# A change to a kernel

A Trainium2 kernel in Tile for eight cores. Each change is traced through the code before it is run; then its result is given, and at the end why.

## The inputs

From the reference program:

~~~python
D_MODEL = 1024
BATCH = 1
SEQ = 1024
DEPTH = 2
CTX_LEN = 256
GRID_W = 64
ROPE_BASE = 10000.0
Q_BLOCK = 128
EPS = 1e-6
D_MIX = D_MODEL
SSD_WIDTH = D_MIX // 2
SSD_HEAD_DIM = 64
SSD_HEADS = SSD_WIDTH // SSD_HEAD_DIM
SSD_GROUPS = 2
SSD_STATE = 128
SSD_CHUNK = 128
CONV_K = 5
XBC_DIM = SSD_WIDTH + 2 * SSD_GROUPS * SSD_STATE
GQA_WIDTH = D_MIX // 4
GQA_HEAD_DIM = 64
GQA_HEADS = GQA_WIDTH // GQA_HEAD_DIM
GQA_KV_HEADS = GQA_HEADS // 2
DIFF_WIDTH = D_MIX // 4
DIFF_V_DIM = 64
DIFF_HEADS = DIFF_WIDTH // DIFF_V_DIM
DIFF_QK_DIM = DIFF_V_DIM // 2
IN_SPLITS = (
    ("xbc", XBC_DIM), ("z", SSD_WIDTH), ("dt", 2 * SSD_HEADS),
    ("gq", GQA_HEADS * GQA_HEAD_DIM), ("gk", GQA_KV_HEADS * GQA_HEAD_DIM),
    ("gv", GQA_KV_HEADS * GQA_HEAD_DIM), ("gg", GQA_WIDTH),
    ("dq", 2 * DIFF_HEADS * DIFF_QK_DIM), ("dk", 2 * DIFF_HEADS * DIFF_QK_DIM),
    ("dv", DIFF_HEADS * DIFF_V_DIM), ("dg", DIFF_WIDTH),
)
IN_COLS = sum(s for _, s in IN_SPLITS)
~~~

The reference program's inputs, by name, type and shape, before any split over the cores:

~~~text
x: bfloat16 [1, 1024, 1024]
c: bfloat16 [1, 1024]
ctx: bfloat16 [1, 256, 1024]
c_ctx: bfloat16 [1024]
w_mod: bfloat16 [2, 1024, 3072]
b_mod: bfloat16 [2, 3072]
g_pre: bfloat16 [2, 1024]
g_post: bfloat16 [2, 1024]
w_in: bfloat16 [2, 1024, 3344]
conv_w: bfloat16 [2, 5, 1024]
conv_b: bfloat16 [2, 1024]
a_log_fwd: bfloat16 [2, 8]
a_log_bwd: bfloat16 [2, 8]
dt_bias_fwd: bfloat16 [2, 8]
dt_bias_bwd: bfloat16 [2, 8]
d_skip: bfloat16 [2, 8]
ssd_norm_g: bfloat16 [2, 512]
q_norm_g: bfloat16 [2, 64]
k_norm_g: bfloat16 [2, 64]
diff_lambda: bfloat16 [2, 4, 32]
diff_norm_g: bfloat16 [2, 64]
w_out: bfloat16 [2, 1024, 1024]
~~~

## The kernel

This version passes the check below. Parts that the changes do not touch are left out, as marked.

~~~python
import contextlib
import heapq
import itertools
import numpy as np
from concourse import mybir
import concourse.bass as bass
F32 = mybir.dt.float32
F16 = mybir.dt.float16
BF = mybir.dt.bfloat16
AF = mybir.ActivationFunctionType
OP = mybir.AluOpType
AX = mybir.AxisListType
G8 = [list(range(8))]
EPS = 1e-6
SIZES = {'wx': 17408, 'wzg': 17408, 'kr2': 12288, 'diag': 10240, 'wqd': 9216, 'wv': 6912, 'vr': 6240, 'u32': 5120, 'kr1': 5120, 'r2': 4096, 'big1': 4096, 'big2': 4096, 'Gl': 4096, 'xbcT': 2688, 'rt1e': 2048, 'rt2e': 2048, 'u32b': 2048, 'ysb': 2048, 'th_a': 2048, 'th_b': 2048, 'convt': 1968, 'rt1k': 1024, 'sqq': 1024, 'qnq': 1024, 'xs0': 1024, 'xs1': 1024, 'dql': 1024, 'g32t': 512, 'cwb': 80}
ESZ = {F32: 4, F16: 2, BF: 2}
ISAP = bass.AP
class Lazy:
    def __init__(self, tile, proto, chain=()):
        self.tile, self.proto, self.chain = tile, proto, chain
    def _do(self, name, *a, **k):
        return Lazy(self.tile, getattr(self.proto, name)(*a, **k), self.chain + ((name, a, k),))
    def __getitem__(self, key):
        return self._do("__getitem__", key)
    def rearrange(self, *a, **k):
        return self._do("rearrange", *a, **k)
# ... lines 27 to 31 left out
    def shape(self):
        return self.proto.shape
    def resolve(self):
        ap = self.tile.view()
        for name, a, k in self.chain:
            ap = getattr(ap, name)(*a, **k)
        return ap
class Dyn:
    def __init__(self, cls, shape, dt):
        self.cls, self.shape, self.dt, self.slot, self.left, self.uid = cls, shape, dt, None, 0, ("dyn", id(self))
        self.idx = len(cls.keep)
        cls.keep.append(self)
    def view(self, slot=None):
        ap = self.cls.phys[self.slot if slot is None else slot][:, :]
# ... lines 46 to 48 left out
class DynClass:
    def __init__(self, phys, window, whole):
        self.phys, self.free, self.keep, self.first, self.window, self.whole = phys, list(range(len(phys))), [], 0, window, whole
    def admits(self, d):
        while self.first < len(self.keep) and self.keep[self.first].slot is not None:
            self.first += 1
        return len(self.free) > 0 and (d.idx - self.first) <= self.window[min(len(self.free), len(self.window)) - 1]
    def tile(self, shape, dt):
        d = Dyn(self, shape, dt)
        return Lazy(d, d.view(0))
def shaped(ap, shape):
    n = int(np.prod(shape[1:]))
    ap = ap[0:shape[0], 0:n]
    if len(shape) > 2:
        nm = "abcde"[:len(shape) - 1]
        ap = ap.rearrange("p (%s) -> p %s" % (" ".join(nm), " ".join(nm)), **{c: int(v) for c, v in zip(nm, shape[1:])})
    return ap
def is_ap(x):
    return isinstance(x, (Lazy, ISAP))
def box(x):
    ap = x.proto if isinstance(x, Lazy) else x
    key = x.tile.uid if isinstance(x, Lazy) else ap.name
    if isinstance(x, Lazy) and x.tile.cls.whole:
        return key, 0, 128, 0, 2048
    sp = str(ap.space)
    if ("SB" not in sp and "PSUM" not in sp) or ap.regs_read():
# ... lines 75 to 77 left out
    p0 = ap.start_partition()
    ext = sum((n - 1) * s for s, n in ap.ap[1:]) + 1
    es = ESZ[ap.dtype]
    return key, p0, p0 + ap.ap[0][1], off * es, (off + ext) * es
def nfree(x):
    ap = x.proto if isinstance(x, Lazy) else x
    return int(np.prod([int(v) for v in ap.shape[1:]]))
class Op:
    __slots__ = ("eng", "fn", "reads", "writes", "dur", "lat", "nbytes", "deps", "succ", "prio", "nd", "start", "end", "avail", "seq", "dyns", "hold", "ln", "back", "coll", "arrive")
class Proxy:
    def __init__(self, rec, eng, real):
        self.rec, self.eng, self.real = rec, eng, real
    def __getattr__(self, name):
        def call(*a, **k):
            self.rec.call(self.eng, self.real, name, a, k)
        return call
def cost(eng, name, a, k):
    aps = [x for x in list(a) + list(k.values()) if is_ap(x)]
    n = max(nfree(x) for x in aps)
    if eng == "PE":
        out = a[0]
        c = nfree(out)
        f = 8 if any((x.proto if isinstance(x, Lazy) else x).dtype == F32 for x in aps[1:]) else 1
        return max(c, 64) * f / 1600.0 * (0.35 if "tile_position" in k else 1.0)
    if eng == "DVE":
        fast = name in ("tensor_tensor", "tensor_copy", "tensor_scalar") and all((x.proto if isinstance(x, Lazy) else x).dtype != F32 and "PSUM" not in str((x.proto if isinstance(x, Lazy) else x).space) for x in aps)
        copy = name in ("tensor_copy", "tensor_scalar") and not any("PSUM" in str((x.proto if isinstance(x, Lazy) else x).space) for x in aps)
        return 0.07 + n / (1900.0 if fast or copy else 960.0)
    if eng == "ACT":
        return 0.12 + n / 1400.0 + (0.12 if is_ap(k.get("scale")) else 0.0)
    d = 0.1 + n / (1050.0 if name in ("affine_select", "memset") else 570.0)
    if OP.pow in a:
        d += 0.35
    return d
class Rec:
    def __init__(self):
        self.ops = []
        self.hist = {}
        self.last = {}
        self.lastcoll = None
        self.classes = []
        self.ticks = 0
    def add(self, eng, fn, reads, writes, dur, lat, nbytes=0):
        o = Op()
        o.eng, o.fn, o.dur, o.lat, o.nbytes = eng, fn, dur, lat, nbytes
        o.seq = len(self.ops)
        o.deps, o.succ, o.hold, o.ln, o.back, o.coll, o.arrive = set(), [], None, 0, 0.0, 0, None
        o.dyns = []
        for x in list(reads) + list(writes):
            if isinstance(x, Lazy) and x.tile not in o.dyns:
                o.dyns.append(x.tile)
        for x, wr in [(x, False) for x in reads] + [(x, True) for x in writes]:
            key, p0, p1, b0, b1 = box(x)
            hs = self.hist.setdefault(key, [])
            keepl = []
            for h in hs:
                (q0, q1, c0, c1, hw, hop) = h
                if hop is o:
                    keepl.append(h)
                    continue
                if (wr or hw) and q0 < p1 and p0 < q1 and c0 < b1 and b0 < c1:
                    o.deps.add(hop)
                    if wr and p0 <= q0 and q1 <= p1 and b0 <= c0 and c1 <= b1 and not isinstance(x, Lazy):
                        continue
                elif isinstance(x, Lazy) and eng == "PE" and hop.eng == "PE" and wr and hw:
                    o.deps.add(hop)
                keepl.append(h)
            keepl.append((p0, p1, b0, b1, wr, o))
            self.hist[key] = keepl
        if eng == "SP":
            p = self.last.get(eng)
            if p is not None and p not in o.deps:
                o.deps.add(p)
                o.hold = p
            self.last[eng] = o
        self.ops.append(o)
        return o
    def call(self, eng, real, name, a, k):
        writes = [a[0] if a and is_ap(a[0]) else k["out"]]
        if k.get("accum_out") is not None:
            writes.append(k["accum_out"])
        reads = [x for x in list(a[1:]) + [v for kk, v in k.items() if kk not in ("out", "accum_out")] if is_ap(x)]
        def fn():
            rs = lambda x: x.resolve() if isinstance(x, Lazy) else x
            getattr(real, name)(*[rs(x) for x in a], **{kk: rs(v) for kk, v in k.items()})
        if name == "dma_start":
            out = k["out"]
            ap = out.proto if isinstance(out, Lazy) else out
            nb = int(np.prod([int(v) for v in ap.shape])) * ESZ[ap.dtype]
            self.add(eng, fn, reads, writes, {"SP": 0.38, "ACT": 0.4, "POOL": 0.5}[eng], 0.0, nb)
        else:
            o = self.add(eng, fn, reads, writes, cost(eng, name, a, k), 0.2 if eng in ("PE", "ACT") else 0.08)
            if eng == "ACT":
                o.ln = 2 if AF.Ln in a else 1 if (AF.Exp in a or AF.Tanh in a) else 0
    def wait(self, d, s):
        if s.arrive is not None and s.arrive[0] is d:
            return s.arrive[1]
        if s.hold is d or (s.eng == d.eng and not d.nbytes):
            return 0.0
        return d.lat if not d.nbytes else 2.1 + d.nbytes / 350e3
    def backward(self, key):
        engs = ["POOL", "PE", "DVE", "ACT", "SP"]
        ready = {e: [] for e in engs}
        free = {e: 0.0 for e in engs}
        ev = []
        for o in self.ops:
            o.nd = len(o.succ)
            if o.nd == 0:
                heapq.heappush(ev, (o.lat if not o.nbytes else 2.1 + o.nbytes / 350e3, -o.seq, o))
        t, done, n = 0.0, 0, len(self.ops)
        while done < n:
            while ev and ev[0][0] <= t + 1e-9:
                _, _, o = heapq.heappop(ev)
                if o is not None:
                    heapq.heappush(ready[o.eng], (-key[o.seq], -o.seq, o))
            progress = False
            for e in engs:
                if free[e] > t + 1e-9 or not ready[e]:
                    continue
                _, _, o = heapq.heappop(ready[e])
                o.prio = t + o.dur
                free[e] = t + o.dur
                done += 1
                progress = True
                for d in o.deps:
                    d.nd -= 1
                    d.back = max(d.back, o.prio + self.wait(d, o))
                    if d.nd == 0:
                        heapq.heappush(ev, (d.back, -d.seq, d))
                self.ticks += 1
                heapq.heappush(ev, (free[e], self.ticks, None))
            if not progress:
                t = max(t, ev[0][0])
    def schedule(self):
        ops = self.ops
        for o in ops:
            for d in o.deps:
                d.succ.append(o)
        for o in reversed(ops):
            o.prio = o.dur + max([s.prio + self.wait(o, s) for s in o.succ], default=o.lat)
        best = None
        for it in range(8):
            order = self.forward()
            span = max(o.end for o in order)
            if best is None or span < best[0]:
                best = (span, order, [d.slot for c in self.classes for d in c.keep])
            key = {o.seq: o.end for o in order}
            for o in ops:
                o.back = 0.0
            self.backward(key)
        for d, slot in zip([d for c in self.classes for d in c.keep], best[2]):
            d.slot = slot
        return best[1]
    def forward(self):
        ops = self.ops
        for c in self.classes:
            c.first, c.free = 0, list(range(len(c.phys)))
            for d in c.keep:
                d.slot, d.left = None, 0
        for o in ops:
            o.nd = len(o.deps)
            for d in o.dyns:
                d.left += 1
        engs = ["POOL", "PE", "DVE", "ACT", "SP"]
        ready = {e: [] for e in engs}
        pend = {e: [] for e in engs}
        free = {e: 0.0 for e in engs}
        dmaq = 0.0
        table = 0
        sticky = None
        ncoll = 0
        ev = []
        tie = itertools.count()
        for o in ops:
            if o.nd == 0:
                heapq.heappush(ready[o.eng], (-o.prio, o.seq, o))
        t = 0.0
        order = []
        times = [0.0]
        done = 0
        n = len(ops)
        rel = []
        while done < n:
            while ev and ev[0][0] <= t + 1e-9:
                _, _, kind, o = heapq.heappop(ev)
                if kind == 0:
                    heapq.heappush(ready[o.eng], (-o.prio, o.seq, o))
                elif kind == 1:
                    o.cls.free.append(o.slot)
            progress = False
            for e in engs:
                if free[e] > t + 1e-9 or not ready[e]:
                    continue
                skipped = []
                pick = None
                if e == "PE" and sticky is not None:
                    nxt = [it for it in ready[e] if it[2].dyns and it[2].dyns[-1] is sticky]
                    if nxt:
                        it = min(nxt)
                        if it[0] - min(ready[e])[0] < 8.0:
                            ready[e].remove(it)
                            heapq.heapify(ready[e])
                            pick = it[2]
                while pick is None and ready[e]:
                    it = heapq.heappop(ready[e])
                    o = it[2]
                    need = [d for d in o.dyns if d.slot is None]
                    if all(d.cls.admits(d) for d in need) and not (o.coll and ncoll):
                        pick = o
                        break
                    skipped.append(it)
                for it in skipped:
                    heapq.heappush(ready[e], it)
                if pick is None:
                    continue
                o = pick
                if e == "PE":
                    sticky = o.dyns[-1]
                for d in o.dyns:
                    if d.slot is None:
                        d.slot = d.cls.free.pop(0)
                o.start = t
                o.end = t + o.dur
                if o.ln and o.ln != table:
                    o.end += 1.3
                    table = o.ln
# ... lines 304 to 310 stand in the diff
                    dmaq = st + o.nbytes / 350e3
                    o.avail = dmaq + 1.2
                else:
                    o.avail = o.end + o.lat
                if o.arrive is not None:
                    ncoll -= 1
                order.append(o)
                done += 1
                progress = True
                for d in o.dyns:
                    d.left -= 1
                    if d.left == 0:
                        heapq.heappush(ev, (o.avail, next(tie), 1, d))
                for s in o.succ:
                    s.nd -= 1
                    if s.nd == 0:
                        r = 0.0
                        for d in s.deps:
                            r = max(r, d.avail + s.arrive[1] - 0.4 if s.arrive is not None and s.arrive[0] is d else d.end if s.hold is d or (d.eng == s.eng and not d.nbytes) else d.avail)
                        heapq.heappush(ev, (r, next(tie), 0, s))
                heapq.heappush(ev, (o.end, next(tie), 2, None))
            if not progress:
                if not ev:
                    raise RuntimeError("schedule stuck with %d of %d" % (done, n))
                t = max(t, ev[0][0])
        return order
def input_shard_spec():
    m = ("core_a", "core_b", "hbm")
    return {
        "x": (None, m, None),
        "ctx": (None, m, None),
        "w_mod": (None, None, m),
        "b_mod": (None, m),
    }
def _consts():
# ... lines 346 to 362 left out
        inv = (10000.0 ** (-np.arange(q, dtype=np.float32) / q)).astype(np.float32)
        return np.concatenate([rows[:, None] * inv, cols[:, None] * inv], 1).astype(np.float32)
    ag, ad = ang(64), ang(32)
    rope = np.concatenate([np.cos(ag), np.cos(ag), -np.sin(ag), np.sin(ag), np.cos(ad), np.cos(ad), -np.sin(ad), np.sin(ad)], 1).astype(np.float32)
    jsel = (np.arange(4)[:, None] == j[None, :]).astype(np.float32).astype(np.float16)
    return c16, c32, rope, jsel
def kernel(tc, ins, outs):
    nc = tc.nc
    rec = Rec()
    V, S, P, T, Q = (Proxy(rec, e, x) for e, x in (("DVE", nc.vector), ("ACT", nc.scalar), ("POOL", nc.gpsimd), ("PE", nc.tensor), ("SP", nc.sync)))
    c16n, c32n, ropen, jseln = _consts()
    c16d = nc.inline_tensor(c16n, name="c16tab")
    c32d = nc.inline_tensor(c32n, name="c32tab")
    roped = nc.inline_tensor(ropen, name="ropetab")
    jseld = nc.inline_tensor(jseln, name="jseltab")
    w_in, w_out = ins["w_in"], ins["w_out"]
    st = contextlib.ExitStack()
    with st:
        cpool = st.enter_context(tc.sbuf_pool(name="cp", bufs=1))
        ppool = st.enter_context(tc.psum_pool(name="pp", bufs=1))
        class Static:
            def __init__(self):
                self.phys = {}
            def tile(self, shape, dt, tag=None, name=None):
                key = tag or name
                nb = int(np.prod(shape[1:])) * ESZ[dt]
                if key not in self.phys:
                    w = (max(SIZES.get(key, 0), nb) + 3) // 4
# ... lines 391 to 398 left out
        rec.classes = [pclass, ptclass]
        dp = st.enter_context(tc.tile_pool(name="dp", bufs=1, space=bass.MemoryType.DRAM))
# ... lines 401 to 408 left out
        def xch(*parts):
            st_ = {}
            def send():
                st_["cm"] = tc.collective(replica_groups=G8, shared_outs=[p[0] for p in parts], sems=len(parts))
                c_ = st_["c"] = st_["cm"].__enter__()
                st_["incs"] = [c_.remote_dma_broadcast_einops(p[1][0], p[1][1], remote_sem=sem, **p[2]) for p, sem in zip(parts, c_.sems)]
# ... lines 415 to 421 left out
            o = rec.add("POOL", send, [p[1][1] for p in parts], [p[0] for p in parts], 0.75 + 0.05 * len(parts), 0.0)
            o.coll = len(parts)
            rec.lastcoll = o
            nb = 0
            for i, p in enumerate(parts):
                nb += int(np.prod([int(v) for v in p[0].shape])) * ESZ[p[0].dtype]
                w_ = rec.add("POOL", lambda i=i: wait(i), [], [p[0]], 0.06, 0.05)
                w_.deps.add(o)
                w_.arrive = (o, 1.6 + nb / 360e3)
# ... lines 431 to 433 left out
        Q.dma_start(out=stackB[0:8, :], in_=ins["c"][0, :].rearrange("(a b) -> a b", b=128))
        Q.dma_start(out=stackB[8:16, :], in_=ins["c_ctx"][:].rearrange("(a b) -> a b", b=128))
        c16 = cp.tile([128, c16n.shape[1]], F16, name="c16")
        S.dma_start(out=c16[:, 0:128], in_=c16d[:, 0:128])
        S.dma_start(out=stackB[16:32, :], in_=ins["g_pre"][:, :].rearrange("l (a b) -> (l a) b", b=128))
        S.dma_start(out=stackB[32:38, :], in_=ins["b_mod"][:, :].rearrange("l (a b) -> (l a) b", b=128))
        wmt = cp.tile([128, 2, 8, 384], BF, tag="kr2", name="wmt")
        Q.dma_start(out=wmt[:, 0], in_=ins["w_mod"][0].rearrange("(k p) n -> p k n", p=128))
        xb = cp.tile([128, 1024], BF, tag="r2", name="xb")
        Q.dma_start(out=xb[:], in_=ins["x"][0])
        cb = cp.tile([128, 256], BF, name="cb")
        for j in range(4):
            Q.dma_start(out=cb[32 * j:32 * j + 32, :], in_=ins["ctx"][0, :, 256 * j:256 * j + 256])
        c32 = cp.tile([128, 260], F32, name="c32")
        Q.dma_start(out=c32[:], in_=c32d[:, :])
        def late_loads():
            ro = 0
            for nm, n in (("q_norm_g", 128), ("k_norm_g", 128), ("diff_lambda", 256), ("dt_bias_fwd", 16), ("dt_bias_bwd", 16), ("a_log_fwd", 16), ("a_log_bwd", 16), ("d_skip", 16)):
                src = ins[nm]
                src = src[:, :, :].rearrange("a b c -> (a b c)") if len(src.shape) == 3 else src[:, :].rearrange("a b -> (a b)")
                P.dma_start(out=rowc[0:1, ro:ro + n], in_=src.unsqueeze(0))
                rof[nm] = ro
                ro += n
        def early_loads():
            S.dma_start(out=stackA[0:80, :], in_=ins["conv_w"][:, :, :].rearrange("l k (t b) -> (l k t) b", b=128))
            S.dma_start(out=stackA[80:96, :], in_=ins["conv_b"][:, :].rearrange("l (t b) -> (l t) b", b=128))
            S.dma_start(out=stackA[96:104, :], in_=ins["ssd_norm_g"][:, :].rearrange("l (t b) -> (l t) b", b=128))
            S.dma_start(out=stackA[104:120, :], in_=ins["g_post"][:, :].rearrange("l (t b) -> (l t) b", b=128))
            for b in range(2):
                S.dma_start(out=stackA[120:122, 64 * b:64 * b + 64], in_=ins["diff_norm_g"][:, :])
        rope = cp.tile([128, 192], F32, name="rope")
        rowc = cp.tile([1, 592], BF, name="rowc")
        rof = {}
        stackA = cp.tile([122, 128], BF, name="stackA")
        early_loads()
        late_loads()
        def gate(t, dep):
            P.tensor_copy(t, dep)
            if rec.lastcoll is not None:
                rec.ops[-1].deps.add(rec.lastcoll)
                rec.ops[-1].hold = rec.lastcoll
        def load_w(l, gates, first=False):
            w = {}
            def ld(name, width, pieces, deps):
                t = cp.tile([128, 8 * width + min(width, 512)], BF, tag=name, name=name)
                tv = t[:, 0:8 * width].rearrange("p (k n) -> p k n", k=8)
                if name == "wzg":
                    w["wz"] = (t, tv, width)
                    w["wg"] = (t[:, 512:], tv[:, :, 512:], width)
                for (d0, s0, n), dep in zip(pieces, deps):
                    if dep is not None:
                        gate(tv[0:1, 0, d0:d0 + 1], dep)
                    Q.dma_start(out=tv[:, :, d0:d0 + n], in_=w_in[l, :, s0:s0 + n].rearrange("(k p) n -> p k n", p=128))
                w[name] = (t, tv, width)
            ld("wdt", 16, [(0, 1536, 16)], [None])
            ld("wx", 1024, [(0, 0, 512), (512, 512, 512)], gates[0:2])
            if first:
                Q.dma_start(out=rope[:], in_=roped[bass.ds(pid_sp * 128, 128), :])
# ... lines 492 to 502 stand in the diff
            for a in range(2):
                gate(wo[0:1, 4 * a, 0:1], dep)
                Q.dma_start(out=wo[:, 4 * a:4 * a + 4, :], in_=w_out[l, 512 * a:512 * a + 512, :].rearrange("(k p) n -> p k n", p=128))
            return wo
# ... lines 507 to 514 left out
        P.memset(mhalf[:], -0.5)
        def rstd(out, ss, n, inv, eps, post=None):
            tmp = sb([128, 8], F32, "rs_tmp")
            P.tensor_scalar(tmp[:, 0:n], ss, inv, eps, OP.mult, OP.add)
            P.tensor_tensor(out, tmp[:, 0:n], mhalf[:, 0:n], OP.pow)
            if post is not None:
                P.tensor_scalar(out, out, post, None, OP.mult)
# ... lines 522 to 528 left out
        V.scalar_tensor_tensor(sc_[:], th[:], 1.0, colB[:, 0:16], OP.add, OP.mult)
# ... lines 530 to 534 left out
        def modulate(l):
            ps = psum()
            for t in range(3):
                for k in range(8):
                    T.matmul(ps[:, 4 * t:4 * t + 4], lhsT=wmt[:, l, k, 128 * t:128 * t + 128], rhs=s4[:, k, :], start=(k == 0), stop=(k == 7))
# ... lines 540 to 542 left out
            V.tensor_tensor(ms[:], m1[:, :, 0:2], m1[:, :, 2:4], OP.add)
            V.tensor_tensor(ms[:], ms[:], colB[:, 32 + 3 * l:35 + 3 * l].unsqueeze(2).to_broadcast([128, 3, 2]), OP.add)
            return ms
        def modexch(l, ms):
            ma = cp.tile([128, 8, 6], F32, name="modall%d" % l)
            xch((ma[:], (ma[:], ms[:].rearrange("p t v -> p (t v)")), dict(repeat="R p f -> S p R f")))
            modall.append(ma[:].rearrange("p r (t v) -> p (r t) v", v=2))
        Am, Bm = [], []
        def coef(l):
# ... lines 552 to 555 left out
            V.scalar_tensor_tensor(A[:], mv[:, :, 8:16], 1.0, gp, OP.add, OP.mult)
            V.tensor_copy(B[:], mv[:, :, 0:8])
            Am.append(A)
            Bm.append(B)
# ... lines 560 to 565 left out
        d0 = ms0[0:1, 0, 0:1]
# ... lines 567 to 575 left out
        def load_G(l):
# ... lines 577 to 583 left out
            Q.dma_start(out=gdram[l][:], in_=g32t[:])
            gflat = gdram[l][:].rearrange("(v j) p -> v (j p)", v=2)
            g = cp.tile([128, 1024], F32, tag="Gl", name="Gl%d" % l)
            Gl.append(g)
            Q.dma_start(out=g[:], in_=gflat[0].partition_broadcast(128))
            if l == 0:
                for j in range(4):
                    Q.dma_start(out=Gc[32 * j:32 * j + 32, :], in_=gflat[1, 256 * j:256 * j + 256].partition_broadcast(32))
# ... lines 592 to 613 left out
        def const_prep():
# ... lines 615 to 623 left out
            V.tensor_reduce(rjc[:].rearrange("p a l h -> p (a l) h"), rtm[:].rearrange("p a j h -> p a h j"), AX.X, OP.add)
        def const_prep2():
            for l in range(2):
# ... lines 627 to 637 left out
                V.tensor_reduce(ls[:], lm[:], AX.X, OP.add)
# ... lines 639 to 641 left out
                V.tensor_scalar(lamt[:, l:l + 1], lamt[:, l:l + 1], -lam_init, None, OP.add)
            V.tensor_scalar(nega[:], nega[:], -1.0, None, OP.mult)
            V.tensor_scalar(negac[:], negac[:], -1.0, None, OP.mult)
        def build_diag(l):
            diag = cp.tile([128, 40, 128], BF, tag="diag", name="diag")
            cwb = cp.tile([128, 40], BF, tag="cwb", name="cwb")
            P.tensor_copy(cwb[:], colA[:, 40 * l:40 * l + 40])
            for a in range(0, 40, 20):
                P.affine_select(diag[:, a:a + 20, :], cwb[:, a:a + 20].unsqueeze(2).to_broadcast([128, 20, 128]), pattern=[[0, 20], [-1, 128]], compare_op=OP.is_equal, fill=0.0, base=0, channel_multiplier=1)
            return diag
        def norm1(l):
            junk = sb([128, 1024], F32, "big1")
            ss = sb([128, 2], F32, "ss")
            rs = sb([128, 2], F32, "rs")
            S.activation(junk[:], h[:], AF.Square, accum_out=ss[:, 0:1])
            S.activation(junk[:, 0:256], hc[:], AF.Square, accum_out=ss[:, 1:2])
            rstd(rs[:, 0:1], ss[:, 0:1], 1, 1.0 / 1024, EPS)
# ... lines 659 to 661 left out
            rstd(rs[:, 1:2], ss[:, 1:2], 1, 1.0 / 1024, EPS)
# ... lines 663 to 665 left out
            for c0, n, src, ri in ((0, 512, h[:, 0:512], 0), (512, 512, h[:, 512:1024], 0), (1024, 256, hc[:], 1)):
                S.activation(nhi[:, c0:c0 + n], src, AF.Copy, scale=rs[:, ri:ri + 1])
                V.scalar_tensor_tensor(nlo[:, c0:c0 + n], src, rs[:, ri:ri + 1], nhi[:, c0:c0 + n], OP.mult, OP.subtract)
# ... lines 669 to 672 left out
        def norm2(l, psu):
# ... lines 674 to 676 left out
            for hf in range(2):
                for k in range(4):
                    kk = 4 * hf + k
                    S.activation(uhi[:, kk, 0:128], psu[hf][:, 128 * k:128 * k + 128], AF.Identity, scale=Am[l][:, 0, kk:kk + 1], bias=Bm[l][:, 0, kk:kk + 1])
            pv = psu[2][:, 0:256].rearrange("p (b j t) -> p b j t", b=2, j=4)
            uv = u32[:].rearrange("p (j b) t -> p b j t", b=2)
            for b in range(2):
# ... lines 684 to 686 left out
                V.tensor_tensor(uv[:, b, :, 128:160], uv[:, b, :, 128:160], Bb, OP.add)
            V.tensor_copy(uhi[:, :, 128:160], u32[:, :, 128:160])
            for hf in range(2):
                for k in range(4):
                    kk = 4 * hf + k
# ... lines 692 to 698 stand in the diff
            lam_init = 0.8 - 0.6 * float(np.exp(-0.3 * l))
            if l == 1:
                psu = norm1(l)
            u32, uhi, ulo = norm2(l, psu)
            def proj(ps, off, wn, c0, n, lo):
# ... lines 704 to 725 left out
            for t0 in range(0, 8, 3):
# ... lines 727 to 732 left out
                S.activation(xbcT[:, t0:t0 + nt, 2:130], pv[:, :, 0:128], AF.Copy)
                V.tensor_copy(xbcT[:, t0:t0 + nt, 134:166], pv[:, :, 128:160])
                if t0 < 6:
                    P.tensor_tensor(ulo[:, 4 * (t0 // 3):4 * (t0 // 3) + 4], u32[:, 4 * (t0 // 3):4 * (t0 // 3) + 4], uhi[:, 4 * (t0 // 3):4 * (t0 // 3) + 4], OP.subtract)
            es = sb([128, 8, 8], F16, "es")
# ... lines 738 to 743 stand in the diff
                diag = build_diag(0)
            psdt = psum()
            proj(psdt, 0, "wdt", 0, 16, False)
            t, _, width = w["wdt"]
            for k in range(8):
# ... lines 749 to 752 left out
            V.tensor_tensor(dtv[:, 0:16], psdt[:, 0:16], dtbl[:, l], OP.add)
            V.tensor_tensor(dtv[:, 16:20], psdt[:, 16:20], dtbc[:, l], OP.add)
# ... lines 755 to 758 left out
            def normA(src, n, tg):
                sq = sb([128, n, 64], F32, "sq" + tg)
                S.activation(sq[:], src, AF.Square)
                s6 = sb([128, n], F32, "s6" + tg)
                V.tensor_reduce(s6[:], sq[:], AX.X, OP.add)
# ... lines 764 to 766 left out
            def normB(src, n, r6, gb, tg, E):
                qn = sb([128, n, 64], F32, "qn" + tg)
                V.tensor_tensor(qn[:], src, r6[:].unsqueeze(2).to_broadcast([128, n, 64]), OP.mult)
                E.tensor_tensor(qn[:], qn[:], gb, OP.mult)
                return qn
            def do_rope(E, src, n, d, tab, tg, out=None):
# ... lines 773 to 776 left out
                E.tensor_tensor(t1[:], src, cosb, OP.mult)
                s0 = rope[:, tab + d:tab + d + hd].unsqueeze(1).to_broadcast([128, n, hd])
                s1 = rope[:, tab + d + hd:tab + 2 * d].unsqueeze(1).to_broadcast([128, n, hd])
                E.tensor_tensor(t2[:, :, 0:hd], src[:, :, hd:d], s0, OP.mult)
                E.tensor_tensor(t2[:, :, hd:d], src[:, :, 0:hd], s1, OP.mult)
                E.tensor_tensor(t1[:] if out is None else out, t1[:], t2[:], OP.add)
                return t1
            def augq(E, dst, src, d):
                E.tensor_copy(dst[:, :, 0:d], src)
                E.tensor_tensor(dst[:, :, d + 1:2 * d], src[:, :, 0:d - 1], dst[:, :, 0:d - 1], OP.subtract)
                P.memset(dst[:, :, d:d + 1], 0.0)
            def dupk(dst, d):
                P.tensor_copy(dst[:, :, d + 1:2 * d], dst[:, :, 0:d - 1])
# ... lines 790 to 829 left out
            V.scalar_tensor_tensor(dt[:], dtv[:], 0.0, dta[:], OP.max, OP.add)
# ... lines 831 to 852 left out
            P.tensor_scalar(dt8[:], dt[:], 8.0, None, OP.mult)
            P.tensor_scalar(ecs[:, 0:16], E[:, 16:32], 0.5, None, OP.mult)
            P.tensor_scalar(ecs[:, 16:20], E[:, 52:56], 0.5, None, OP.mult)
            P.tensor_scalar(dsk[:, 0:8], rbc[:, rof["d_skip"] + 8 * l:rof["d_skip"] + 8 * l + 8], 0.5, None, OP.mult)
            P.tensor_scalar(dsk[:, 8:10], rjc[:, RJ["d_skip"], l, :], 0.5, None, OP.mult)
            def intra_rr(nh, dAo, m_u, tg):
                out = []
                for d in range(2):
                    rr = sb([128, nh, 128], F16, "rr%d_%d" % (nh, d))
                    P.tensor_tensor(rr[:], m_u[d].unsqueeze(1).to_broadcast([128, nh, 128]), dA[:, dAo + nh * d:dAo + nh * d + nh].unsqueeze(2).to_broadcast([128, nh, 128]), OP.mult)
                    out.append(rr)
# ... lines 864 to 878 left out
            proj(psv, 0, "wv", 0, 384, False)
            projc(psv, 384, "wv", lambda j: (64 * (j // 2), 128 + 64 * j), 64, False)
# ... lines 881 to 886 left out
            if not last:
                augq(P, qaug[:, 4:5], qnc[:, 0:1], 64)
                augq(P, daq[:, 8:10], qcv[:, 0:2], 32)
# ... lines 890 to 894 left out
            for t in range(2):
                for b in range(4):
                    src = vcd[4 * t + b].rearrange("(j q) (v d) -> q j v d", j=4, v=2)
                    Q.dma_start(out=vctx[32 * b:32 * b + 32, t, 0:2, :], in_=src[:, 0::2, 0, :])
                    Q.dma_start(out=vctx[32 * b:32 * b + 32, t, 2:6, :], in_=src[:, :, 1, :])
            L8 = [intra_L(8, rr8, (GT, LT), d) for d in range(2)]
            def silu2(out, src, n, tag):
# ... lines 902 to 914 left out
            kcx = cp.tile([128, 6, 256], F16, tag="wv", name="kcx")
# ... lines 916 to 969 left out
            def conv(t0):
# ... lines 971 to 980 left out
                V.scalar_tensor_tensor(uc[:, t0:t0 + nt], tt[:, 0:nt], 1.0, pv, OP.add, OP.mult)
            ev = edges[:].rearrange("p r (t e) -> p r t e", e=8)
            left = ev[:, bass.ds(pid_v, 1)].rearrange("p a t e -> p (a t) e")
            right = ev[:, bass.ds(pid_v + 2, 1)].rearrange("p a t e -> p (a t) e")
# ... lines 985 to 1004 left out
            P.tensor_copy(bc4[:].rearrange("p a g r t -> p (a g) r t"), uc[:, 4:8, 132:164].unsqueeze(2).to_broadcast([128, 4, 2, 32]))
# ... lines 1006 to 1032 left out
            def intra_x(nh, xt, dto, dk):
                x3_ = xt.rearrange("p (h d) -> p h d", d=64)
                xdk = sb([128, nh, 64], F16, "xdk%d" % nh)
                P.tensor_tensor(xdk[:], x3_, dk.unsqueeze(2).to_broadcast([128, nh, 64]), OP.mult)
                xds = []
                for d in range(2):
                    xd = sb([128, nh, 64], F16, "xd%d_%d" % (nh, d))
                    P.tensor_tensor(xd[:], x3_, dt8[:, dto + nh * d:dto + nh * d + nh].unsqueeze(2).to_broadcast([128, nh, 64]), OP.mult)
                    xds.append(xd)
                return xdk, xds
            def intra_G(nh, ng, bT, cT, m_s):
# ... lines 1044 to 1047 left out
                for d in range(2):
                    Gm = sb([128, ng, 128], F16, "Gm%d_%d" % (nh, d))
                    V.tensor_tensor(Gm[:], ps[:, 0:128 * ng].rearrange("p (g q) -> p g q", g=ng), m_s[d].unsqueeze(1).to_broadcast([128, ng, 128]), OP.mult)
                    Gms.append(Gm)
# ... lines 1052 to 1067 left out
            for d in range(2):
                xsc = sb([128, 4, 2, 64], F16, "xsc%d" % d)
                for j in range(4):
                    P.tensor_tensor(xsc[:, j], xcv, sx[:, d, j].unsqueeze(2).to_broadcast([128, 2, 64]), OP.mult)
                xscs.append(xsc)
            P.tensor_copy(snd[:, :, 256:258], E[:, 32:48].rearrange("p (d h) -> p h d", d=2))
            P.tensor_copy(snd[:, :, 258:260].rearrange("p (j h) d -> p j h d", h=2), E[:, 56:72].rearrange("p (j d h) -> p j h d", j=4, d=2))
# ... lines 1075 to 1095 left out
            rcv = cp.tile([128, 8, 260], F32, tag="wx", name="rcv1")
            xch((rcv[:], (rcv[:], snd[:]), dict(rearrange="R p S f -> S p R f")))
            passS(1)
            passA(6, 7)
            passV(0)
            hist = cp.tile([128, 8, 256], F32, tag="wqd", name="hist")
            def hs(i, kd):
                return hist[:, i, 64 * kd:64 * kd + 64]
# ... lines 1104 to 1110 stand in the diff
                for i in range(2, 7):
                    step(hs(i + 1, 2), hs(i, 2), i, 2)
                    step(hs(6 - i, 3), hs(7 - i, 3), 7 - i, 3)
                step(hs(0, 0), hs(7, 2), 7, 2)
                step(hs(7, 1), hs(0, 3), 0, 3)
# ... lines 1116 to 1118 left out
                if not last:
                    P.memset(hs(0, 2), 0.0)
                    P.memset(hs(7, 3), 0.0)
                    P.tensor_copy(hs(1, 2), rc(0, 2))
                    P.tensor_copy(hs(6, 3), rc(7, 3))
# ... lines 1124 to 1138 left out
            if not last:
                mxc = sb([128, 3], F32, "mxc")
                krow = [(0, slice(0, 128)), (1, slice(0, 64)), (1, slice(64, 128))]
                for kd in range(3):
                    a, rw = krow[kd]
                    ps = pclass.tile([128, 512], F32)
                    for j in range(4):
                        ks = j // 2 if kd == 0 else 2 + j
                        T.matmul(ps[32 * j:32 * j + 32, 0:256], lhsT=qcA[rw, a, 32 * j:32 * j + 32], rhs=kcx[rw, ks, :], start=True, stop=True, tile_position=(rw.start, 32 * j))
                    V.tensor_reduce(mxc[:, kd:kd + 1], ps[:, 0:256], AX.X, OP.max)
# ... lines 1149 to 1163 left out
            if not last:
# ... lines 1165 to 1168 left out
                for kd in range(3):
                    a, rw = krow[kd]
                    ps = pbig()
                    for t in range(2):
                        for j in range(4):
                            ks = j // 2 if kd == 0 else 2 + j
                            T.matmul(ps[:, 128 * t + 32 * j:128 * t + 32 * j + 32], lhsT=kcx[rw, ks, 128 * t:128 * t + 128], rhs=qcB[rw, a, 32 * j:32 * j + 32], start=True, stop=True)
                    S.activation(ptc[:, kd], ps[:, 0:256].rearrange("p (a b) -> p a b", a=2), AF.Exp, scale=(0.125 if kd == 0 else 32.0 ** -0.5))
# ... lines 1177 to 1180 left out
                for kd in range(3):
                    for t in range(2):
                        for j in range(4):
                            vh = j // 2 if kd == 0 else 2 + j
                            T.matmul(po_[32 * j:32 * j + 32, 65 * kd:65 * kd + 65], lhsT=ptc[:, kd, t, 32 * j:32 * j + 32], rhs=vctx[:, t, vh, :], start=(t == 0), stop=(t == 1), tile_position=(0, 32 * j))
# ... lines 1186 to 1202 left out
            def att_d1(o, ng, tg):
# ... lines 1204 to 1209 left out
                V.tensor_tensor(dd[:], on[:, 0::2], on[:, 1::2], OP.add)
# ... lines 1211 to 1213 left out
                V.tensor_reduce(s4_[:, 0:ng], dq_[:], AX.X, OP.add)
# ... lines 1215 to 1220 left out
            def ssd_a(y, nh, off, eo, gate, cross, tg):
                for d in range(2):
                    t_ = sb([128, nh, 64], F32, "yo" + tg)
                    V.tensor_tensor(t_[:], off[d].rearrange("p (h d) -> p h d", d=64), ecs[:, eo + nh * d:eo + nh * d + nh].unsqueeze(2).to_broadcast([128, nh, 64]), OP.mult)
                    V.tensor_tensor(y, y, t_[:].rearrange("p h d -> p (h d)"), OP.add)
                V.tensor_tensor(y, y, gate, OP.mult)
# ... lines 1227 to 1239 left out
            for d in range(2):
# ... lines 1241 to 1243 left out
                offs.append(ps[:])
# ... lines 1245 to 1336 left out
~~~

## The check

Each version is built for the chip and then run in the instruction-level simulator with its race detector on. The run must end, and the outputs must be finite and agree with the reference within bounds. A version can fail by a data race, a semaphore race, a deadlock, NaN or inf, wrong values, a read of memory that it has not written, or a refusal by the build. The simulator fills memory that was never written with NaN and refuses most reads of bytes that still belong to an earlier tile. Tile gives a tile its slot at its first write; tiles of one tag take their slots in the order in which the code first writes them, while other ready work may be reordered; a deadlock over slots is found when the kernel is built.

## Change 1, to the kernel above

~~~diff
--- before.py
+++ after.py
@@ -304,7 +304,9 @@
                 free[e] = o.end
                 if o.coll:
                     ncoll = o.coll
-                    dmaq = max(o.end + 0.4, dmaq)
+                    o.end = max(o.end, dmaq + 0.4)
+                    free[e] = o.end
+                    dmaq = o.end + 0.4
                     o.avail = dmaq
                 elif o.nbytes:
                     st = max(o.end + 0.9, dmaq)
@@ -492,11 +494,15 @@
                 Q.dma_start(out=c16[:, 128:], in_=c16d[:, 128:])
             ld("wqg", 384, [(0, 1552, 384)], gates[2:3])
             ld("wqd", 512, [(0, 2320, 512)], gates[3:4])
+            def rest():
+                ld("wv", 384, [(0, 1936, 128), (128, 2832, 256)], [gates[4], None])
+                ld("wzg", 1024, [(0, 1024, 512), (512, 2064, 256), (768, 3088, 256)], [gates[5], gates[6], None])
+                if first:
+                    gate(wmt[0:1, 1, 0, 0:1], gates[3])
+                    Q.dma_start(out=wmt[:, 1], in_=ins["w_mod"][1].rearrange("(k p) n -> p k n", p=128))
             if first:
-                gate(wmt[0:1, 1, 0, 0:1], gates[3])
-                Q.dma_start(out=wmt[:, 1], in_=ins["w_mod"][1].rearrange("(k p) n -> p k n", p=128))
-            ld("wv", 384, [(0, 1936, 128), (128, 2832, 256)], [gates[4], None])
-            ld("wzg", 1024, [(0, 1024, 512), (512, 2064, 256), (768, 3088, 256)], [gates[5], gates[6], None])
+                return w, rest
+            rest()
             return w
         def load_wo(l, dep):
             wo = cp.tile([128, 8, 1024], BF, tag="wzg", name="wo")
@@ -692,7 +698,7 @@
                     V.tensor_scalar(u32[:, kk, 0:128], psu[hf][:, 128 * k:128 * k + 128], Am[l][:, 0, kk:kk + 1], Bm[l][:, 0, kk:kk + 1], OP.mult, OP.add)
             return u32, uhi, ulo
         psu = norm1(0)
-        w = load_w(0, [None, d0, d0, d0, d0, d0, d0], True)
+        w, rest0 = load_w(0, [None, d0, d0, d0, d0, d0, d0], True)
         coef(0)
         for l in range(2):
             last = l == 1
@@ -738,6 +744,8 @@
             for i, a in enumerate((2, 128, 134, 164)):
                 P.tensor_copy(es[:, :, 2 * i:2 * i + 2], xbcT[:, :, a:a + 2])
             xch((edges[:], (edges[:, 1:9, :], es[:].rearrange("p t e -> p (t e)")), dict(repeat="R p f -> S p R f")))
+            if l == 0:
+                rest0()
             if l == 0:
                 const_prep()
                 const_prep2()
@@ -1104,7 +1112,7 @@
             def rc(i, kd):
                 return rcv[:, i, 64 * kd:64 * kd + 64]
             def step(dst, src, i, kd):
-                V.scalar_tensor_tensor(dst, src, rcv[:, i, 256 + kd:257 + kd], rc(i, kd), OP.mult, OP.add)
+                (P if kd % 2 else V).scalar_tensor_tensor(dst, src, rcv[:, i, 256 + kd:257 + kd], rc(i, kd), OP.mult, OP.add)
             def scan():
                 step(hs(2, 2), rc(0, 2), 1, 2)
                 step(hs(5, 3), rc(7, 3), 6, 3)
~~~

### Trace

**Step 1. Hunks in order.**
- Hunk 1, `forward`: a collective's modelled end becomes `max(o.end, dmaq + 0.4)`. Also set are `free[e]`, `dmaq` and `o.avail`. Only Python floats change, so the emitted order can move.
- Hunk 2, `load_w`: the loads of `wv`, `wzg` and the second half of `wmt` move into `rest()`. With `first` true the function returns `(w, rest)`. Tags touched are `wv`, `wzg` and `kr2`.
- Hunk 3: the layer 0 call unpacks `w, rest0`.
- Hunk 4: `rest0()` is called after the `edges` exchange for `l == 0`.
- Hunk 5, `step`: odd `kd` goes to `P`, even `kd` stays on `V`. It touches `hist` (tag `wqd`) and `rcv` (tag `wx`).

**Step 2. Hunk 1: can the order become illegal or never end?**
Take a send with start 10.0, duration 0.8 and `dmaq` 14.0. Previously `o.end` was 10.8 and `dmaq` became max(11.2, 14.0) = 14.0. Now `o.end` is 14.4, `free["POOL"]` is 14.4 and `dmaq` is 14.8. With `dmaq` 5.0, `o.end` stays 10.8 and `dmaq` becomes 11.2.

The later push `heapq.heappush(ev, (o.end, next(tie), 2, None))` reads the new `o.end`, so an event exists at the instant when Pool is free again. An operation is still released only when `s.nd == 0`, so every order remains topological in `deps`. A second send is still held by `not (o.coll and ncoll)`, and `ncoll` falls at each operation with `arrive`.

One question remains for the PSUM slots: could another order leave `admits` false for ever? `admits` lets a later `Dyn` pass only within `window`, indexed by the free count. The window numbers are in left-out lines, so this guard cannot be worked through with values. The guard does not depend on times. The scheduler already tries eight orders per build, and any stuck one would raise, so the guard is exercised on many orders. It remains a small residual risk.

**Step 3. Hunks 2 and 3: names and return shapes.**
For `l = 0`, `first` is True and `return w, rest` matches `w, rest0 = load_w(...)`. For `l = 1`, `first` keeps its default False, `rest()` runs at once and `return w` is unchanged. `rest` closes over `w`, `l`, `gates`, `first` and `ld`, all local to that call, so the later rebinding of the outer `l` cannot alter it.

The `gates` list has seven entries, and `gates[3]` to `gates[6]` are `d0`. `ld("wv", ...)` has two pieces and two deps; `ld("wzg", ...)` has three and three. Shapes are unchanged: `wv` is 9·384·2 = 6912 bytes and `wzg` is (8192 + 512)·2 = 17408 bytes, equal to `SIZES`. No space is added.

**Step 4. Does anything read the deferred weights before `rest0()` is recorded?**
The recorder makes a dependency only on an earlier recorded operation, so a read recorded before the load would see unwritten memory. The keys `wv`, `wzg`, `wz` and `wg` enter `w` in `rest0()`. The printed reads of `wv` are `proj(psv, 0, "wv", 0, 384, False)` and the following `projc`, far below the `edges` exchange. A missing key read earlier would also be a plain Python error. The printed code before `rest0()` includes `coef(0)`, `norm2`, the `xbcT` loop, the `es` copies and the `edges` exchange. The `xbcT` loop fills eight tiles of 128 columns, the width of `wx`, which `load_w` still loads directly.

The other deferred buffer is `wmt[:, 1]`, read by `modulate(1)`. That call is not printed. `modulate(0)` must come before `d0 = ms0[0:1, 0, 0:1]` and reads `wmt[:, 0]`, loaded at the start. `modulate(1)` had to follow the old load in `load_w`. Whether it lies before or after the exchange is left out. Layer 1's coefficients are not needed until `norm2(1, ...)`, so nothing printed forces an early call. This stays open as the main unseen place.

**Step 5. Do the moved writes destroy anything?**
In the previous version `wv` and `wzg` were live from `load_w` until their projections, so no tile between those points could share their tags. The printed later tenants are `kcx` on `wv` and `wo` on `wzg`; both are recorded after `rest0()`. Their writes depend on earlier reads through the `hist` records. The same argument covers `kr2` up to the reading of `wmt[:, 1]`.

**Step 6. Do the gates form a cycle?**
`gate` adds `rec.ops[-1].deps.add(rec.lastcoll)`. At `rest0()` `lastcoll` is the `edges` send, because `xch` stands directly above. The chain is therefore `es` copies, send, gate copy, then DMA on SP. The send needs `es`, hence `xbcT`, hence `wx`; none of these needs `wv`, `wzg` or `wmt[:, 1]`.

SP is chained by `o.deps.add(p)`, always to an earlier recorded operation, so later SP loads wait behind the deferred ones but never the reverse. The remote side waits only on peers' sends, and no peer's send of this exchange depends on these loads. No cycle arises.

The first gate of `wv` writes column 0 and the DMA of the same columns overwrites it. That WAW is recorded by `box`, and Tile tracks it as well. The ungated second pieces write disjoint columns, 128 to 383 for `wv` and 768 to 1023 for `wzg`.

**Step 7. Hunk 5: the recurrence on two engines.**
- First: `step(hs(2, 2), rc(0, 2), 1, 2)` on Vector writes `hist[:, 2, 128:192]`. `step(hs(5, 3), rc(7, 3), 6, 3)` on Pool writes `hist[:, 5, 192:256]`.
- Loop, i = 2: Vector makes `hs(3, 2)` from `hs(2, 2)`; Pool makes `hs(4, 3)` from `hs(5, 3)`.
- i = 4: Vector makes `hs(5, 2)`; Pool makes `hs(2, 3)` from `hs(3, 3)`.
- i = 6: Vector makes `hs(7, 2)`; Pool makes `hs(0, 3)` from `hs(1, 3)`.
- After the loop: Vector makes `hs(0, 0)` from `hs(7, 2)`; Pool makes `hs(7, 1)` from `hs(0, 3)`.

Each chain stays wholly on one engine. Blocks are 64 contiguous columns, so the byte ranges are disjoint. Readers on other engines get their order from tracked accesses to `hist`.

The Trainium skill's GPSIMD page warns that consecutive Pool instructions do not form a barrier between Q7 cores when one reads partitions another core wrote. Here output, both tensors and the scalar column all cover the same 128 partitions, so each core reads its own sixteen.

**Step 8. Is the Pool instruction legal?**
Operands are `hist`, `rcv[:, i, 256 + kd:257 + kd]` and `rcv` blocks, all fp32 in SBUF. `rcv` comes from `cp.tile`, so the skill's rule that GpSimd cannot access PSUM is kept. The scalar is a [128, 1] fp32 column. The printed Pool code uses `tensor_scalar` with two operations and `tensor_tensor`, but no `scalar_tensor_tensor`. The Trainium skill does not say whether Pool accepts that form, so a refusal by the build remains possible. `Proxy.call` takes `a[0]` as the write and the three other APs as reads, which is right. Multiply then add in fp32 keeps the values.

**Step 9. Weighing.**
No certain fault was found. The riskiest new access is the late `wmt[:, 1]` and weight load; for the printed reads of `wv` it is closed by `proj(psv, 0, "wv", ...)` standing after `rest0()`. Open points, in order, are Pool's acceptance of `scalar_tensor_tensor`, the unseen place of `modulate(1)`, and the slot guard under new orders. The forecast is that the version passes.

Verdict before the run: it passes the check (chance of passing: 77 in 100).

### Result

The version was refused by the build.

~~~text
ValueError: I-1370: Engine Pool is invalid for TensorScalarPtr instruction. Must be DVE. A scalar_tensor_tensor runs only on the Vector engine (DVE), and the compiler refuses the program. Use nc.vector.scalar_tensor_tensor
~~~

## Trying a fix

Step 8 named this risk. In `step`, `P if kd % 2 else V` sends `scalar_tensor_tensor` to Pool, which I-1370 refuses as TensorScalarPtr. The repair must keep odd `kd` on Pool without a pointer scalar, so it uses two `tensor_tensor` operations. No other printed Pool line has this form.

~~~diff
--- before.py
+++ after.py
@@ -1113,5 +1113,9 @@
                 return rcv[:, i, 64 * kd:64 * kd + 64]
             def step(dst, src, i, kd):
-                (P if kd % 2 else V).scalar_tensor_tensor(dst, src, rcv[:, i, 256 + kd:257 + kd], rc(i, kd), OP.mult, OP.add)
+                if kd % 2:
+                    P.tensor_tensor(dst, src, rcv[:, i, 256 + kd:257 + kd].to_broadcast([128, 64]), OP.mult)
+                    P.tensor_tensor(dst, dst, rc(i, kd), OP.add)
+                else:
+                    V.scalar_tensor_tensor(dst, src, rcv[:, i, 256 + kd:257 + kd], rc(i, kd), OP.mult, OP.add)
             def scan():
                 step(hs(2, 2), rc(0, 2), 1, 2)
~~~

Pool already runs `tensor_tensor` with a broadcast operand. `dst` never equals `src` or an `rcv` block, so it can hold the product, and each Q7 core reads only its own partitions. No space is added. The new risk is the broadcast of a [128, 1] slice; the refusal may also hide a fault in the deferred loads, chiefly the unseen `modulate(1)`. Both look small. Chance of passing: 85 in 100.

The patched version passed the check.

The run confirms that the build accepts the split step and that the deferred loads and the new order pass the check; the patched version was not run on a chip. The patch cures the fault for the check and keeps odd `kd` on Pool. It gives up the single instruction, issuing two per odd step. "must keep odd `kd` on Pool without a pointer scalar" goes too far: the message limits only `scalar_tensor_tensor`.

## Why change 1 failed

The deciding rule comes from the build's message: a `scalar_tensor_tensor` runs only on the Vector engine, whatever its operands, dtypes or order. The recorder cannot catch a breach, because `Rec.call` forwards the name unaltered and `cost` prices any name on Pool. Before the change, `step` used `V` for every `kd`.

On a chip. The build refuses this version, so no program exists and nothing reaches a chip.

The trace in hindsight. Step 8 asked the right question and noted that the printed Pool code has "no `scalar_tensor_tensor`", then left it at "a refusal by the build remains possible". Step 9 listed this first among the open points and still forecast a pass, which assumed acceptance without a line to support it.

The printed code held a strong hint: each printed `scalar_tensor_tensor` in the passing kernel is on `V`, including the one in `step`, whose `hist` and `rcv` operands are fp32 in SBUF. Pool gets other instructions, `tensor_tensor` among them. That is evidence, not the rule, which no printed line states.

In step 2 the sentence that the guard does not depend on times is false: `admits` reads `free`, which `forward` refills through timed events. Eight trials prove nothing about a new order either, so the step was right to keep a residual risk. Two slips changed nothing: step 6 calls the ungated piece of `wzg` its second, but it is the third, and step 8 names `Proxy.call` where the reads and writes are picked in `Rec.call`.

Step 7's check of the two chains, all on the same 128 partitions, stands against the code. The pass of the patched version also settles, for this check, the other two open points of step 9: the place of `modulate(1)` and the slot guard.

To carry over. When a change moves an instruction from the Vector engine to Pool, check that Pool accepts that exact instruction, not only that its operands lie in SBUF. `scalar_tensor_tensor` is refused there. The patched version splits each odd `kd` step into a `tensor_tensor` multiply by the broadcast column and a `tensor_tensor` add, both on Pool.
